# A change to a kernel

A Trainium2 kernel in raw Bass. Each change is traced through the code before it is run; then its result is given, and at the end why.

## The inputs

From the reference program:

~~~python
D_MODEL = 1024
BATCH = 1
SEQ = 1024
DEPTH = 1
GRID_W = 64
CTX_LEN = 256
MIX_DIM = D_MODEL
ATT_DIM = MIX_DIM // 2
CONV_DIM = MIX_DIM - ATT_DIM
HEAD_DIM = 64
N_HEADS = ATT_DIM // HEAD_DIM
NA_ROWS = 8
NA_COLS = 16
CONV_WIDTH = 31
D_FF = 4 * D_MODEL
IN_PROJ_DIM = 3 * ATT_DIM + 2 * CONV_DIM
N_MOD = 6
ROPE_BASE = 10000.0
EPS = 1e-6
MEM_LEN = 256
N_HEADS_MLA = 8
QK_NOPE_DIM = 64
QK_ROPE_DIM = 32
QK_HEAD_DIM = QK_NOPE_DIM + QK_ROPE_DIM
V_HEAD_DIM = 64
Q_LORA_RANK = 3 * D_MODEL // 8
KV_LORA_RANK = D_MODEL // 4
MLA_WIDTH = N_HEADS_MLA * V_HEAD_DIM
CONV_WIDTH_2 = D_MODEL // 2
CONV_K = 3
N_HEADS_MEM = 4
MEM_HEAD_DIM = 128
MEM_WIDTH = N_HEADS_MEM * MEM_HEAD_DIM
N_BRANCH = 3
Q_BLOCK = 128
IN_SIZES = (Q_LORA_RANK, KV_LORA_RANK, QK_ROPE_DIM,
            CONV_WIDTH_2, CONV_WIDTH_2, CONV_WIDTH_2,
            MEM_WIDTH,
            MLA_WIDTH, CONV_WIDTH_2, MEM_WIDTH,
            N_BRANCH * D_MODEL)
IN_WIDTH = sum(IN_SIZES)
def setup_inputs(seed=0):
    out = dict(first_inputs(seed))
    for name, value in second_inputs(seed + 1).items():
        if name != "x":
            out[name + "_2"] = value
    return out
def setup_inputs(seed=0):
    import zlib
    import numpy as np
    out = dict(_drawn_inputs(seed))
    spreads = {}
    factors = {'ctx': 2.682,
     'norm1_g': 8.0,
     'norm2_g': 5.147,
     'dw_bias': 8.0,
     'conv_ln_g': 8.0,
     'conv_ln_b': 8.0,
     'rpb': 6.693,
     'b_gate_2': 4.6,
     'q_norm_g_2': 8.0,
     'kv_norm_g_2': 7.921,
     'q_head_g_2': 8.0,
     'k_head_g_2': 8.0,
     'mem_norm_g_2': 8.0,
     'mem_q_g_2': 8.0,
     'mem_k_g_2': 8.0,
     'conv_b_2': 6.959}
    for name, (base, spread) in spreads.items():
        noise = np.random.default_rng([zlib.crc32(name.encode()), seed]).standard_normal(out[name].shape)
        drawn = base * np.exp(spread * noise) if base else spread * noise
        out[name] = __import__('jax').numpy.asarray(drawn.astype(out[name].dtype))
    for name, factor in factors.items():
        out[name] = (out[name] * factor).astype(out[name].dtype)
    return out
~~~

## The kernel

This version passes the check below. Parts that the changes do not touch are left out, as marked.

~~~python
import collections
import itertools
from contextlib import ExitStack
import numpy as np
import concourse.bass as bass
from concourse import mybir
F32 = mybir.dt.float32
F32R = mybir.dt.float32r
I32 = mybir.dt.int32
ALU = mybir.AluOpType
ACT = mybir.ActivationFunctionType
AX = mybir.AxisListType.X
P = 128
T = 1024
# ... lines 15 to 18 left out
CTX = 256
# ... lines 20 to 22 left out
HEADS = 8
HD = 64
NA_R, NA_C = 8, 16
# ... lines 26 to 28 left out
K_ROWS, K_COLS = 12, 32
# ... lines 30 to 34 left out
NOPE = 64
# ... lines 36 to 42 left out
for _name, _n in [("c", 16), ("b_ada", 48), ("norm1", 8), ("norm2", 8), ("final", 8), ("norm_2", 8),
                  ("memn", 8), ("ln_g", 4), ("ln_b", 4), ("dwb", 4), ("dww", 4 * TAPS), ("b_gate", 24),
                  ("qn", 3), ("kvn", 2), ("qh", 1), ("kh", 1), ("cw", 12), ("cb", 4), ("mq", 1), ("mk", 1),
# ... lines 46 to 60 left out
KINDS = {
# ... lines 62 to 68 left out
    "heads": [("hd", 2 * HEADS), ("mh", 0)],
    "branch": [("br2", 8), ("br0", 8), ("br1", 8)],
}
SHARED = {tag: (kind, stages[:i]) for kind, stages in KINDS.items() for i, (tag, _) in enumerate(stages)}
COUNTS = {f"{tag}_{what}": 1 for tag, _ in KINDS["rms"] for what in ("root", "rs", "spread")} \
# ... lines 74 to 76 left out
def build(nc, x_t, ctx_t, mem_t, w_ada, w_ada_late, units, small, rope_c, rope_s, na_bias, positions, out, x_spill,
          rs_spill, v_spill):
    def sbuf_map():
        at = (nc.sbuf_base + 63) // 64 * 64
        return at, at + 43 * 1024 + 512
    base, arena = sbuf_map()
    def fixed(name, shape, offset, dt=F32):
        return nc.alloc_sbuf_tensor_at(name, [P, *shape], dt, offset=base + offset)
    def place(name, shape, kib, dt=F32):
        return nc.alloc_sbuf_tensor_at(name, [P, *shape], dt, offset=arena + int(kib * 1024))
    KIB = 1024
    w_raw = fixed("w_raw", [2, 1024], 0)
    w_hi = fixed("w_hi", [2, 1024], 8 * KIB, F32R)
    w_lo = fixed("w_lo", [2, 1024], 16 * KIB, F32R)
    tmp = fixed("tmp", [4, T], 24 * KIB)
    ident = fixed("ident", [P], 40 * KIB)
    ones = fixed("ones", [P], 40 * KIB + 512)
    par = fixed("par", [N_SMALL], 41 * KIB)
    der = fixed("der", [N_DERIVED], 41 * KIB + (4 * N_SMALL + 31) // 32 * 32)
    assert 4 * N_SMALL + 32 + 4 * N_DERIVED <= 2 * KIB
    def sp_(name, n=1, k=0):
        return par[:, SMALL[name] + k:SMALL[name] + k + n]
# ... lines 99 to 102 left out
    eps_col = der[:, 107:108]
# ... lines 104 to 108 left out
    ada_buf = [place(f"ada_buf{g}", [KD, HALF], at) for g, at in enumerate([128, 144, 0, 16])]
# ... lines 110 to 121 left out
    q_rot = [place(f"q_rot{j}", [TT, P], at) for j, at in enumerate([165, 169, 173, 33])]
# ... lines 123 to 127 left out
    v_ctx_raw = fixed("v_ctx_raw", [2, CTX], 28 * KIB)
# ... lines 129 to 131 left out
    bias_t = [place("bias0", [2, KEYS], 37)] + [fixed(f"bias{n}", [2, KEYS], (19 + 5 * n) * KIB) for n in range(1, 4)]
# ... lines 133 to 151 left out
    mlp_sums = fixed("mlp_sums", [3, HALF], 24 * KIB)
    mlp_blk = fixed("mlp_blk", [4, HALF], 30 * KIB)
    w_slot5 = fixed("w_slot5", [HALF], 38 * KIB)
    nf_sum = place("nf_sum", [4, T], 64)
    q_h = place("q_h", [HEADS, T], 0)
    k_h = place("k_h", [HEADS, T], 64)
    v2 = place("v2", [TT, HALF], 128)
    q_lat = place("q_lat", [NQL, T], 0)
    lat_sq = place("lat_sq", [NQL + NKVL, T], 12)
    rs1 = place("rs1", [T // 4], 92)
# ... lines 162 to 168 stand in the diff
    angle = [place("angle0", [T], 80), place("angle1", [T], 84), place("angle2", [T], 88)]
    sine_at = place("sine_at", [T], 92)
    kvl_hi = place("kvl_hi", [NKVL, T], 144, F32R)
    kvl_lo = place("kvl_lo", [NKVL, T], 152, F32R)
    sin2 = place("sin2", [T], 160)
    pos_i = nc.alloc_sbuf_tensor_at("pos_i", [P, T], I32, offset=arena + 92 * 1024)
    o_heads = place("o_heads", [4, T], 144)
# ... lines 176 to 178 left out
    z_pad = fixed("z_pad", [T + 2], 28 * KIB)
# ... lines 180 to 187 left out
    far_hi = [place(f"far{n}_hi", [4, HALF], at, F32R) for n, at in ((1, 128), (2, 144), (3, 160))]
    far_lo = [place(f"far{n}_lo", [4, HALF], at, F32R) for n, at in ((1, 136), (2, 152), (3, 168))]
    sums = fixed("sums", [3, HALF], 34 * KIB)
# ... lines 191 to 196 left out
    assert arena + 178 * KIB + 768 <= nc.sbuf_usable_end
    prob = nc.alloc_sbuf_tensor_at("prob", [P, 2, T], F32, offset=base + 24 * KIB)
    prob_t = nc.alloc_sbuf_tensor_at("prob_t", [P, 2, TT, P], F32, offset=base + 32 * KIB)
    prob_odd = place("prob_odd", [2, T], 160)
    region = nc.alloc_psum_tensor("region", [P, 2, T], F32)
    aux = nc.alloc_psum_tensor("aux", [P, T], F32)
# ... lines 203 to 205 left out
    def sem(name):
        tag, _, what = name.partition("_")
        if tag in SHARED:
            name = f"{SHARED[tag][0]}_{what}"
        if name not in sems:
            sems[name] = nc.alloc_semaphore(name)
        return sems[name]
    def reach(e, name, value):
        tag, _, what = name.partition("_")
        if tag in SHARED:
            kind, before = SHARED[tag]
            value = value + sum(COUNTS.get(f"{t}_{what}", n) for t, n in before)
        e.wait_ge(sem(name), value)
# ... lines 219 to 228 left out
        def add(self, name, n=1):
# ... lines 230 to 237 left out
        pe.matmul(dst, wh, xh, start=first, stop=False)
        pe.matmul(dst, wh, xl, start=False, stop=False)
        return pe.matmul(dst, wl, xh, start=False, stop=last)
# ... lines 241 to 292 left out
    def project_tokens(pe, use, xh, xl, nk, tiles, cols, rhs):
        r = use % 2
        wait_region(pe, use)
        for i, t in enumerate(tiles):
# ... lines 297 to 303 left out
    QTR = T // 4
    assert QTR == CTX
    def packed_sums(pe, dst, src, rows=P):
        for q in range(4):
            last = pe.matmul(dst[32 * q:32 * q + 32], ones[0:rows, 0:32], src[:, q * QTR:(q + 1) * QTR], start=True, stop=True)
        return last
    def spread(pe, dst, packed):
        for q in range(4):
            pick = ident[:, 32 * q:32 * q + 1].broadcast_to([P, P])
            last = pe.matmul(dst[:, q * QTR:(q + 1) * QTR], pick, packed, start=True, stop=True)
        return last
    def column_sums(pe, tag, src, nk, width, rows=P, ready=None):
        for k in range(nk):
            reach(pe, f"{tag}_sq", k + 1)
            for lo in range(0, width, HALF):
                n = min(HALF, width - lo)
                last = pe.matmul(aux[0:rows, lo:lo + n], ones[0:rows, 0:rows], src(k)[:, lo:lo + n],
# ... lines 321 to 334 left out
    def rms_act(e, ch, tag, src, nk, width, n, scale_from_ready=None, tmp=tmp, rs=3, root=True):
# ... lines 336 to 342 left out
        if root:
            root_act(e, tag, tmp[:, rs, 0:width], aux[:, 0:width], n, eps_col)
    def root_act(e, tag, dst, src, n, eps):
        e.activation(dst, src, ACT.Sqrt, scale=1.0 / n, bias=eps).then_inc(sem(f"{tag}_root"), 1)
    def inverse_dve(e, tag, k, root):
        reach(e, f"{tag}_root", k)
        e.reciprocal(root, root).then_inc(sem(f"{tag}_rs"), 1)
        reach(e, f"{tag}_rs", k)
    def rms_pe(e, tag, nk, width, tmp=tmp):
        column_sums(e, tag, lambda k: tmp[:, k % 2], nk, width)
    def rms_dve(e, ch, tag, width, tmp=tmp, rs=3):
        inverse_dve(e, tag, 1, tmp[:, rs, 0:width])
    def norm_act(e, ch, tag, nk, width, hi, scale, bias, func=ACT.Identity, tmp=tmp):
# ... lines 356 to 361 left out
    def norm_dve(e, ch, tag, nk, width, src, hi, lo, tmp=tmp, rs=None):
# ... lines 363 to 366 left out
        for k in range(nk):
            if k >= 2:
                reach(e, f"{tag}_lo", k - 1)
            e.tensor_tensor(tmp[:, k % 2, 0:width], src(k), (tmp[:, 3] if rs is None else rs)[:, 0:width], ALU.mult)\
# ... lines 371 to 404 left out
    def ada_mod_dve(e, ch, g):
# ... lines 406 to 408 left out
        bias = sp_("b_ada", 16).rearrange("p (s k) -> p s k", s=2)[:, :, 2 * g:2 * g + 2].unsqueeze(3).broadcast_to([P, 2, 2, 2])
        e.tensor_tensor(made, turned, bias, ALU.add).then_inc(sem("ada_mod"), 1)
        reach(e, "ada_mod", g + 1)
        gain = sp_("norm1", 2, 2 * g).unsqueeze(2).broadcast_to([P, 2, 2])
        ch(e.scalar_tensor_tensor(out=der[:, 64:80].rearrange("p (two k) -> p k two", two=2)[:, 2 * g:2 * g + 2],
                                  in0=two_streams(8 + 2 * g, 2), scalar=1.0, in1=gain, op0=ALU.add, op1=ALU.mult))
    def first_sums_pe(e):
        for k in range(KD):
            reach(e, "r1_sq", k + 1)
            for q in range(4):
                last = e.matmul(aux[32 * q:32 * q + 32, 0:QTR], ones[:, 0:32], tmp[:, k % 2, q * QTR:(q + 1) * QTR],
# ... lines 420 to 427 left out
    def first_norm_dve(e, ch):
# ... lines 429 to 431 left out
        inverse_dve(e, "r1", 1, tmp[:, 3, 0:QTR])
# ... lines 433 to 435 left out
        for k in range(KD):
            if k >= 2:
                reach(e, "n1_lo", k - 1)
            e.tensor_tensor(tmp[:, k % 2], x_sb[:, k], aux[:], ALU.mult).then_inc(sem("n1_nm"), 1)
# ... lines 440 to 445 left out
    def first_pair_pe(e, pos):
# ... lines 447 to 463 left out
        spread(e, aux[:], tmp[:, 3, 0:QTR]).then_inc(sem("r1_spread"), 1)
# ... lines 465 to 475 left out
    def first_act(e):
        root_act(e, "r1", tmp[:, 3, 0:QTR], aux[:, 0:QTR], D, eps_col)
# ... lines 478 to 486 left out
    def constants_dve(e, ch):
        ch(e.memset(eps_col, EPS))
# ... lines 489 to 492 left out
        ch(e.tensor_scalar(qh_s, sp_("qh"), QK ** -0.5, None, ALU.mult))
        ch(e.tensor_tensor(both_g, sp_("final", 8), sp_("norm_2", 8), ALU.mult))
        ch(e.tensor_scalar(mq_s, sp_("mq"), P ** -0.5, None, ALU.mult))
# ... lines 496 to 513 left out
    def late_end_dve(e, ch):
        reach(e, "late_tr", 1)
        turned = late_turned.rearrange("p (n two) -> p n two", two=2)
        ch(e.tensor_tensor(mod_x[:, 16:16 + N_LATE], turned[:, :, 0], sp_("b_ada", N_LATE, 16), ALU.add))
        ch(e.scalar_tensor_tensor(out=a2, in0=mod_x[:, 32:40], scalar=1.0, in1=sp_("norm2", 8), op0=ALU.add, op1=ALU.mult))
    SWAP = [(i + 16) % 32 for i in range(32)]
    def proj1_pe(e, pos):
# ... lines 521 to 531 left out
        def turn_v(j):
# ... lines 533 to 536 left out
            for t in range(TT):
                e.transpose(aux[:, t * P:(t + 1) * P], tmp[:, 2 + j % 2, t * P:(t + 1) * P], ident[:])
# ... lines 539 to 563 left out
    def proj1_act(e, pos, ch):
        def v_out_act(j):
            reach(e, "v_tr", j + 1)
            if j >= 2:
                reach(e, f"v_spill{j % 2}", 16)
            copy(e, v_out[:, j % 2], aux[:].rearrange("p (t c) -> p t c", c=P)).then_inc(sem("v_turned"), 1)
            reach(e, "v_turned", j + 1)
            e.dma_start(v_spill[j].rearrange("(t p) c -> p t c", p=P), v_out[:, j % 2]).then_inc(sem(f"v_spill{j % 2}"), 16)
# ... lines 572 to 666 left out
    class Attention:
        def __init__(self, tag, heads, nkeys, bufs, score, v_of, store, bias=None, extra=None, beside_pe=None, beside_dve=None,
# ... lines 669 to 671 left out
            self.tag, self.n, self.nkeys, self.nkt = tag, heads * TT, nkeys, nkeys // P
# ... lines 673 to 677 left out
        def pe(self, e, pos):
# ... lines 679 to 683 left out
            def turn(i):
# ... lines 685 to 689 left out
                for b in range(self.nkt):
                    last = e.transpose(aux[:, b * P:(b + 1) * P], self.prob[:, i % 2, b * P:(b + 1) * P], ident[:])
# ... lines 692 to 711 left out
        def act(self, e, pos, ch):
# ... lines 713 to 725 left out
            def move(i):
# ... lines 727 to 729 left out
                copy(e, self.prob_t[:, i % 2, 0:self.split], aux[:, 0:self.split * P].rearrange("p (b k) -> p b k", k=P))\
# ... lines 731 to 786 left out
    def na_pe(e, pos):
        assert pos.use % 2 == 0
        def scores(i):
# ... lines 790 to 796 left out
            rows = [slice(0, 64), slice(64, 128)]
# ... lines 798 to 804 left out
            for lo, n in ((0, 8), (8, 4)):
                for s in range(2):
                    at = CTX + lo * K_COLS
# ... lines 808 to 1011 left out
    def ln_act(e, pos, ch):
# ... lines 1013 to 1017 left out
        e.dma_start(pos_i[RR], positions.partition_broadcast(P - NOPE)).then_inc(sem("pos_ld"), 16)
# ... lines 1019 to 1021 left out
    class Joined:
        def __init__(self, a, b):
            self.parts = a, b
        def __getitem__(self, at):
            rows, k, cols = at
            return self.parts[k // 4][rows, k % 4, cols]
# ... lines 1028 to 1060 left out
    def r2_sums_pe(e, h):
        reach(e, "r2_acc", 6)
        reach(e, "r2_sq", 8 + h)
        for q in range(4):
            t = slice(h * HALF + q * P, h * HALF + (q + 1) * P)
            rows = slice(32 * q, 32 * q + 32)
            e.matmul(aux[rows, h * HALF:h * HALF + P], ones[:, 0:32], tmp[:, 2, t], start=True, stop=False)
            last = e.matmul(aux[rows, h * HALF:h * HALF + P], ones[:, 0:32], tmp[:, 1, t], start=False, stop=True)
# ... lines 1069 to 1075 left out
    def out1_dve(e, pos, ch):
# ... lines 1077 to 1107 left out
        def inverse(h):
            inverse_dve(e, "r2", h + 1, tmp[:, 3, h * P:(h + 1) * P])
# ... lines 1110 to 1131 left out
    table_spill = [v_spill[n, 0:HALF].rearrange("(p a) c -> p (a c)", p=P - NOPE) for n in (1, 2)]
    def sine_act(e, which):
        dst = (sine_at, angle[0])[which]
        reach(e, "angle", which + 1)
        e.activation(dst[RR], angle[2][RR], ACT.Sin).then_inc(sem("table"), 1)
        reach(e, "table", which + 1)
        e.dma_start(table_spill[which], dst[RR]).then_inc(sem("pos_ld"), 16)
    def out1_act(e, pos, ch):
# ... lines 1140 to 1156 left out
        def root(h):
            reach(e, "r2_sqmm", h + 1)
            root_act(e, "r2", tmp[:, 3, h * P:(h + 1) * P], aux[:, h * HALF:h * HALF + P], D, eps_col)
# ... lines 1160 to 1177 left out
    def angle_dve(e, ch, step):
        base, turns, rest = (x[RR] for x in angle)
        c1 = 6.28125
        c2 = float(np.float32(np.round((TWO_PI - c1) * 2 ** 21) / 2 ** 21))
# ... lines 1182 to 1185 left out
        if step == 0:
            reach(e, "pos_ld", 16)
            ch(e.tensor_copy(base, pos_i[RR]))
        elif step == 1:
            ch(e.tensor_scalar(base, base, par[RR, SMALL["invf"]:SMALL["invf"] + 1], None, ALU.mult))
        elif n == 0:
            ch(e.tensor_scalar(turns, base, 1.0 / TWO_PI, quarter, ALU.mult, ALU.add))
        elif n == 1:
            ch(e.tensor_scalar(turns, turns, magic, magic, ALU.add, ALU.subtract))
        elif n == 2:
# ... lines 1196 to 1198 left out
        elif n == 3:
            ch(e.scalar_tensor_tensor(out=rest, in0=turns, scalar=-c2, in1=rest, op0=ALU.mult, op1=ALU.add))
        elif n == 4:
            ch(e.scalar_tensor_tensor(out=rest, in0=turns, scalar=-c3, in1=rest, op0=ALU.mult, op1=ALU.add))
        elif n == 5:
            ch(e.tensor_scalar(rest, rest, shift, 3.1415925, ALU.add, ALU.min))
        elif n == 6:
# ... lines 1206 to 1210 left out
    def mlp_pe(e, pos):
# ... lines 1212 to 1239 left out
        for g in range(1, MLP_GROUPS):
            for i in range(2):
                def set_free():
# ... lines 1243 to 1245 left out
                    elif i:
# ... lines 1247 to 1250 left out
    def tiles_pe(e, g):
        c, added, made = tile_chunk(g), 8 * (g - 2), FF_TILES + 8 * g
        near, far = slice(0, HALF), slice(HALF, T)
        def products(d, t, ks):
            at, s, cols = chunk_of(c + d)
            wh, wl = w_hi[at, s, cols], w_lo[at, s, cols]
# ... lines 1257 to 1285 left out
    def mlp_act(e, pos, ch, high):
# ... lines 1287 to 1349 left out
        for d in range(KD):
# ... lines 1351 to 1358 left out
            e.activation(nf_sum[:, 1 if d else 3], x1[:, d], ACT.Square, scale=sp_("final", 1, d)).then_inc(sem("nf_sq"), 1)
# ... lines 1360 to 1436 left out
    nf_a, nf_b = tmp[:, 3, 0:QTR], tmp[:, 3, QTR:2 * QTR]
    def nf_sums_pe(e):
        reach(e, "nf_acc", 14)
        packed_sums(e, aux[:, 0:QTR], nf_sum[:, 2]).then_inc(sem("nf_sqmm"), 1)
        packed_sums(e, aux[:, HALF:HALF + QTR], nf_sum[:, 3]).then_inc(sem("nf_sqmm"), 1)
# ... lines 1442 to 1477 left out
    def nf_dve(e, pos, ch):
        reach(e, "nf_sqmm", 2)
        e.tensor_scalar(nf_a, aux[:, 0:QTR], 1.0 / D, EPS, ALU.mult, ALU.add).then_inc(sem("nf_a"), 1)
        reach(e, "nf_a", 1)
        e.scalar_tensor_tensor(out=nf_b, in0=nf_a, scalar=EPS * D, in1=aux[:, HALF:HALF + QTR],
                               op0=ALU.mult, op1=ALU.add).then_inc(sem("nf_b"), 1)
        inverse_dve(e, "nf", 1, nf_b)
# ... lines 1485 to 1491 left out
    RR = slice(NOPE, P)
    LATS = NQL + NKVL
    lat_sums = {"rq": (range(NQL), aux[:, 0:QTR]), "rk": (range(NQL, LATS), aux[:, HALF:HALF + QTR])}
    lat_scale = place("lat_scale", [2, QTR], 94)
    def lat_pe(e, pos):
        def sums(tag):
            blocks, dst = lat_sums[tag]
            reach(e, "lat_sq", blocks[-1] + 1)
            for q in range(4):
                for i in blocks:
                    last = e.matmul(dst[32 * q:32 * q + 32], ones[:, 0:32], lat_sq[:, i, q * QTR:(q + 1) * QTR],
# ... lines 1503 to 1508 left out
        for i, (n, k) in enumerate(LAGGED):
# ... lines 1510 to 1524 left out
            elif n == 1:
# ... lines 1526 to 1538 left out
    def lat_act(e, pos, ch):
        def root(n, tag, blocks):
            reach(e, f"{tag}_mm", 1)
            root_act(e, tag, lat_scale[:, n], lat_sums[tag][1], P * blocks, eps_col)
# ... lines 1543 to 1555 left out
        norm_act(e, ch, "nq", NQL, T, ql_hi, lambda k: sp_("qn", 1, k), None)
# ... lines 1557 to 1559 left out
        copy(e, k_pe[RR], region[RR, use % 2]).then_inc(free[use % 2], 1)
        norm_act(e, ch, "nk", NKVL, T, kvl_hi, lambda k: sp_("kvn", 1, k), None)
    def lat_dve(e, pos, ch):
        r = RR
# ... lines 1564 to 1568 left out
        ch(e.memset(q_table[0:NOPE], 1.0))
        ch(e.tensor_copy(q_table[NOPE:QK], cos2[NOPE:QK]))
# ... lines 1571 to 1574 left out
        inverse_dve(e, "rq", 1, lat_scale[:, 0])
        reach(e, "rq_spread", 1)
        norm_dve(e, ch, "nq", NQL, T, lambda k: q_lat[:, k], ql_hi, ql_lo, rs=pv_flat)
        inverse_dve(e, "rk", 1, lat_scale[:, 1])
        reach(e, "rk_spread", 1)
        norm_dve(e, ch, "nk", NKVL, T, lambda k: kv_lat[:, k], kvl_hi, kvl_lo, rs=pv_flat)
    def k_turn_dve(e, ch, h):
        r, step = RR, h - 1
        if step == 0:
            ch(e.tensor_scalar(k_turned[r], k_pe[r], sp_("khr")[r], None, ALU.mult))
        elif step == 1:
            ch(e.stream_shuffle(tmp[r, 1], k_turned[r], SWAP))
        elif step == 2:
            ch(e.tensor_tensor(tmp[r, 1], tmp[r, 1], sin2[r], ALU.mult))
        elif step == 3:
            ch(e.tensor_tensor(k_turned[r], k_turned[r], cos2[r], ALU.mult))
        elif step == 4:
            ch(e.tensor_tensor(k_turned[r], k_turned[r], tmp[r, 1], ALU.add))
    class Head:
        def __init__(self, unit, off, last_of_unit, x, nk, m, rows, made, dst, finish, ready=None, before=None,
                     width=T):
            self.unit, self.off, self.last_of_unit, self.x, self.nk, self.m = unit, off, last_of_unit, x, nk, m
            self.rows, self.made, self.dst, self.finish, self.ready, self.before = rows, made, dst, finish, ready, before
            self.width = width
            self.packed = width == T
# ... lines 1600 to 1615 stand in the diff
                reach(e, f"{tag}_sq", h + 1)
                if h >= 2:
                    reach(e, f"{tag}_root", h - 1)
                rows, bank, width = self.heads[h].rows, (h % 2) * HALF, self.heads[h].width
                src = tmp[0:rows, 2 + h % 2]
                if self.wide:
                    for a in range(2):
                        for q in range(4):
                            at = (2 * q + a) * P
                            last = e.matmul(aux[32 * q:32 * q + 32, bank:bank + P], half_ones[0:rows, a], src[:, at:at + P],
                                            start=(a == 0), stop=(a == 1))
                elif self.heads[h].packed:
                    last = packed_sums(e, aux[:, bank:bank + QTR], src, rows)
                else:
                    last = e.matmul(aux[:, bank:bank + width], ones[0:rows], src[:, 0:width], start=True, stop=True)
                last.then_inc(sem(f"{tag}_ss"), 1)
            def spread_scale(h):
                if self.heads[h].packed:
# ... lines 1634 to 1636 left out
                    spread(e, pv_flat, self.scale_at[:, h % 2]).then_inc(sem(f"{tag}_spread"), 1)
            for h, head in enumerate(self.heads):
# ... lines 1639 to 1644 left out
                if h >= 2 and not self.wide:
                    spread_scale(h - 2)
            n = len(self.heads)
            sums(n - 1)
            if not self.wide:
                spread_scale(n - 2)
            if meanwhile:
                meanwhile()
            if not self.wide:
                spread_scale(n - 1)
        def act(self, e, pos, ch):
            tag = self.tag
# ... lines 1657 to 1672 stand in the diff
                    e.wait_ge(unit_done, head.unit + 1)
                else:
                    parts += 1
                    reach(e, f"{tag}_part", parts)
                if h >= 2:
                    reach(e, f"{tag}_ss", h - 1)
                if head.before:
                    head.before(e, h)
# ... lines 1681 to 1684 left out
                s = min(head.made, head.rows)
                e.activation(tmp[0:s, 2 + h % 2, 0:head.width], head.dst[0:s], ACT.Square).then_inc(sem(f"{tag}_sq"), 1)
            root(len(self.heads) - 1)
        def dve(self, e, pos, ch, beside=None):
            tag = self.tag
            def finish(h):
                packed = self.heads[h].packed
                if self.wide:
                    self.reach_wide(e, h)
                elif packed:
                    reach(e, f"{tag}_spread", sum(x.packed for x in self.heads[:h + 1]))
                rs = self.wide[h % 3] if self.wide else pv_flat if packed else self.scale_at[:, h % 2]
                self.heads[h].finish(e, ch, self.heads[h].dst, rs)
                e.sem_inc(sem(f"{tag}_sc"), 1)
# ... lines 1699 to 1705 stand in the diff
                    beside(e, ch, h)
            for h in range(len(self.heads) - late, len(self.heads)):
                finish(h)
    def scaled(gain, rows=P):
        def finish(e, ch, dst, rs):
            ch(e.scalar_tensor_tensor(out=dst[0:rows], in0=dst[0:rows], scalar=gain[0:rows], in1=rs[0:rows],
                                      op0=ALU.mult, op1=ALU.mult))
        return finish
    def q_finish(e, ch, dst, rs):
# ... lines 1715 to 1734 stand in the diff
        for g in range(4):
            use = pos.next_use()
            last = project_tokens(e, use, kvl_hi, kvl_lo, NKVL, range(2 * g, 2 * g + 2), HALF,
                                  lambda w, k: w[:, s, k * HALF:(k + 1) * HALF])
            last.then_inc(unit_done if g == 3 else sem("uv_part"), 1)
    def uv_act(e, pos, ch):
        for g in range(4):
            use = pos.next_use()
            reach(e, "hd_sc", 2 * HEADS - 1 if g == 3 else HEADS + 4)
# ... lines 1744 to 1749 left out
            if g == 1:
                reach(e, "hd_sc", HEADS + 1)
                e.wait_ge(unit_done, UNIT0["uv"])
                copy(e, q_hi[:, 0], q_h[:, 0]).then_inc(sem("qk_hi"), 1)
                copy(e, k_hi[:, 0], k_h[:, 0]).then_inc(sem("qk_hi"), 1)
    assert UNIT0["uv"] % 2 == 1
    q_hi = fixed("q_hi", [2, T], 8 * KIB, F32R)
    k_hi = fixed("k_hi", [2, T], 16 * KIB, F32R)
    q_lo = place("q_lo", [HEADS, T], 0, F32R)
    k_lo = place("k_lo", [HEADS, T], 64, F32R)
    MLA_N = HEADS * TT // 2
    probs = [prob, prob_odd]
    def mla_pe(e, pos):
# ... lines 1763 to 1775 left out
        def turn(i, s):
            reach(e, "mla_prob", 2 * i + s + 1)
            for half in range(2):
                if s or i:
                    reach(e, "mla_pt", 4 * i + 2 * s + half - 1)
                for b in range(4 * half, 4 * half + 4):
                    last = e.transpose(aux[:, b * P:(b + 1) * P], probs[i % 2][:, s, b * P:(b + 1) * P], ident[:])
# ... lines 1783 to 1802 left out
    def mla_act(e, pos, ch):
# ... lines 1804 to 1814 left out
        def move(i, s, half):
# ... lines 1816 to 1818 left out
            copy(e, prob_t[:, s, 4 * half:4 * half + 4], aux[:, half * HALF:half * HALF + HALF].rearrange("p (b k) -> p b k", k=P))\
                .then_inc(sem("mla_pt"), 1)
        for i in range(MLA_N + 1):
# ... lines 1822 to 1826 left out
            if i < MLA_N:
                exps(i, 1)
                h = i // 4 + 1
                if i % 4 == 0 and h < HEADS:
                    hi(h, q_h, q_hi)
                if i % 4 == 1 and h < HEADS:
                    hi(h, k_h, k_hi)
        pos.use += 2 * MLA_N
    def mla_dve(e, pos, ch):
        def low(h, n):
            full, high, below = ((q_h, q_hi, q_lo), (k_h, k_hi, k_lo))[n]
# ... lines 1838 to 1852 left out
        def store(i):
            h = i // 4
            rows = slice(64 * (h % 2), 64 * (h % 2) + 64)
            reach(e, "mla_summed", 2 * i + 2)
            for s in range(2):
                t = 2 * (i % 4) + s
                last = e.tensor_copy(o_heads[rows, h // 2, t * P:(t + 1) * P], pv[64 * s:64 * s + 64, i % 2, 0:P])
# ... lines 1860 to 1865 left out
        for i in range(MLA_N + 2):
# ... lines 1867 to 1874 left out
            if i < MLA_N:
                maxes(i, 1)
                h = i // 4 + 1
                if i % 4 == 1 and h < HEADS:
                    low(h, 0)
                if i % 4 == 2 and h < HEADS:
# ... lines 1881 to 1883 left out
    turned = [aux[:], pv_flat]
# ... lines 1885 to 1903 left out
    def gate_dve(e, pos, ch, tag, src=None):
# ... lines 1905 to 1926 left out
    def branch_act(e, pos, ch, b, behind=None):
        u0 = UNIT0[f"br{b}"]
        for p in range(4):
            for dd in range(2):
# ... lines 1931 to 1934 left out
                e.activation(tmp[:, dd], region[:, use % 2], ACT.Sigmoid, bias=sp_("b_gate", 1, 8 * b + 2 * p + dd))\
# ... lines 1936 to 1939 left out
    def branch_dve(e, pos, ch, b, first=False, behind=None, ahead=None):
# ... lines 1941 to 1963 left out
    far_f32 = fixed("far_f32", [4, HALF], 32 * KIB)
# ... lines 1965 to 1978 left out
    def far_lows_dve(e, tag, sums_at, k):
        far_hi, far_lo = sums_at
        for n, (which, slot) in enumerate(FAR_ORDER):
# ... lines 1982 to 1988 left out
    def far_act(e, tag, sums_at, k):
        for n, (which, slot) in enumerate(FAR_ORDER):
            reach(e, f"{tag}_made", 3 * k + n + 1)
            copy(e, sums_at[0][which][:, k], far_f32[:, slot]).then_inc(sem(f"{tag}_hi"), 1)
    def last_sum_dve(e, ch, tag, sums_at, ks=range(4)):
# ... lines 1994 to 2013 left out
    def beside_branch_dve(e, ch, p):
# ... lines 2015 to 2017 left out
        elif p == 2:
            last_sum_dve(e, ch, "far", br_far)
    def beside_branch_act(e, p):
# ... lines 2021 to 2023 left out
        elif p == 3:
# ... lines 2025 to 2032 left out
    class Pair:
        def __init__(self, chunk, number, blocks, diff, loads, banks, before, x_sums, tag, work):
            self.c, self.n, self.blocks, self.diff, self.loads = chunk, number, blocks, diff, loads
            self.banks, self.before, self.tag, self.work = banks, before, tag, work
# ... lines 2037 to 2050 left out
    def add_pair_chunks(pair, free_of, ends=(None, None)):
# ... lines 2052 to 2054 left out
        for j, (src, load, step) in enumerate([(a11, l11, None), (a11, None, s + 3), (a21, None, s + 2), (pair.diff, None, s + 1),
# ... lines 2056 to 2070 left out
    set_x = (aux[:, 0:HALF], aux[:, HALF:], region[:, 1, 0:HALF])
# ... lines 2072 to 2074 left out
    def tile_bank(g, d):
        if d % 2 == 0:
            return pv_flat
        return aux[:] if g % 2 else region[:, 0]
# ... lines 2079 to 2118 left out
    wide_banks = [(aux[:, 0:HALF], aux[:, HALF:], pv[:, 0]), (region[:, 0, 0:HALF], region[:, 0, HALF:], region[:, 1, 0:HALF])]
# ... lines 2120 to 2137 left out
    def pair_pe(e, pair, banks_free=None):
        for j in range(7):
            e.wait_ge(chunk_ready, pair.done(j))
            if j == 0 and pair.before is not None:
                e.wait_ge(second_sum, pairs[pair.before].summed(5))
                e.wait_ge(near_end, pair.before + 1)
# ... lines 2144 to 2157 left out
            at, s, cols = chunk_of(pair.c + j)
            wh, wl = w_hi[at, s, cols], w_lo[at, s, cols]
# ... lines 2160 to 2167 left out
    def part_pe(e, pos, c):
# ... lines 2169 to 2171 left out
        at, s, cols = chunk_of(c)
        wh, wl = w_hi[at, s, cols], w_lo[at, s, cols]
# ... lines 2174 to 2181 left out
    def highs_act(e):
        def high(upto):
            while high.next < min(upto, N_CHUNKS):
                c, at = chunks[high.next], chunk_of(high.next)
# ... lines 2186 to 2191 left out
                copy(e, w_hi[at], c.src).then_inc(sem("chunk_hi"), 1)
# ... lines 2193 to 2237 left out
    def mlp_blocks_sp(e):
        for s, u, half, freed in block_loads:
            if freed is not None:
                e.wait_ge(chunk_ready, freed + 1)
            elif s == 5:
# ... lines 2243 to 2246 left out
    def chunks_pool(e):
        for pair in cv_pairs:
            pair_pool(e, pair)
        for p, pair in enumerate(br_pairs):
# ... lines 2251 to 2300 left out
    def cv_dve(e, pos, ch):
# ... lines 2302 to 2304 left out
        for j in range(4):
            w = lambda k: sp_("cw", 1, 3 * j + k)
# ... lines 2307 to 2320 left out
            ch(e.tensor_scalar(res, z_pad[:, 0:T], w(0), sp_("cb", 1, j), ALU.mult, ALU.add))
# ... lines 2322 to 2347 left out
    def last_branch_act(e, pos, high):
        for p in range(4):
            pair = br_pairs[p]
            bias = [sp_("b_gate", 1, 8 + 2 * p + dd) for dd in range(2)]
# ... lines 2352 to 2386 left out
    mem_scale = head_scale
    tmp_m = place("tmp_m", [4, CTX], 80)
    mem_heads = Heads("mh", [
        Head(UNIT0["mkq"] + h, 0, True, (h2_hi, h2_lo), KD, P, P, P, q_mem[:, h], scaled(mq_s)) for h in range(MH)
    ] + [
        Head(UNIT0["mkq"] + MH + h, 0, True, (hm_hi, hm_lo), KD, P, P, P, m_k[:, h], scaled(sp_("mk")),
# ... lines 2393 to 2402 left out
    def mem_sums_pe(e):
        reach(e, "mem_sum", 2 * KD - 1)
        e.matmul(aux[:, 0:CTX], ones[:], mem_sum[:, 0], start=True, stop=True).then_inc(sem("mem_mm"), 1)
# ... lines 2406 to 2439 left out
    def x3_dve(e, ch, j):
        reach(e, f"x3_ld{j // 4}", 32 if j < 4 else 16)
        ch(e.scalar_tensor_tensor(out=x3[:, j], in0=x3[:, j], scalar=sp_("final", 1, j), in1=rs1_again[:],
# ... lines 2443 to 2447 left out
    def out2_act(e, pos, ch):
        e.wait_ge(chunk_done, LAST_PAIR_END)
        for h in range(2):
            e.dma_start(x3[:, 4 * h:4 * h + 4], x_spill[:, 4 * h:4 * h + 4]).then_inc(sem(f"x3_ld{h}"), 16)
            if h == 0:
                e.dma_start(rs1_again[:], rs_spill.rearrange("q t -> (q t)").partition_broadcast(P)).then_inc(sem("x3_ld0"), 16)
# ... lines 2454 to 2478 left out
    with nc.Block() as block:
        @block.sync
        def _(sp):
# ... lines 2482 to 2529 left out
                sp.sem_inc(raw_loaded[s], 16 * SKIPPED_UNITS // 2)
                sp.wait_ge(chunk_ready, slot_free(s))
                load(UNIT0["lat"] + s, s)
            sp.wait_ge(chunk_done, mlp_pairs[-1].done(6))
            sp.dma_start(sin2[RR], table_spill[0]).then_inc(sem("pos_ld"), 16)
            sp.dma_start(cos2[RR], table_spill[1]).then_inc(sem("pos_ld"), 16)
            load_range(UNIT0["lat"] + 2, UNIT0["uk"])
# ... lines 2537 to 2542 stand in the diff
                    load(u, u % 2)
            load_range(UNIT0["uk"] + 6, UNIT0["cv"])
            for u in range(UNIT0["cv"], UNIT0["br1"] + 2):
                if u - UNIT0["cv"] in (2, 3):
                    sp.wait_ge(unit_done, UNIT0["cv"])
                else:
# ... lines 2549 to 2561 left out
        def _(pool):
# ... lines 2563 to 2575 left out
            pool.memset(ones[:], 1.0).then_inc(sem("consts"), 1)
# ... lines 2577 to 2594 left out
            reach(pool, "mla_scored", HEADS * TT)
# ... lines 2596 to 2603 left out
        def _(act):
# ... lines 2605 to 2612 left out
            act.activation(silu_wide[:].rearrange("p k (n two) -> p k n two", two=2),
                           sp_("c", 16).rearrange("p (k two) -> p k two", two=2).unsqueeze(2).broadcast_to([P, KD, 16, 2]),
# ... lines 2615 to 2621 left out
            rms_act(act, ch, "rc", lambda k: ctx_sb[:, k], KD, CTX, D, rs=2)
# ... lines 2623 to 2641 left out
            reach(act, "hd_sc", 2 * HEADS)
# ... lines 2643 to 2646 left out
            root_act(act, "rm", tmp_m[:, 3], aux[:, 0:CTX], D, eps_col)
            norm_act(act, ch, "nm", KD, CTX, hm_hi, lambda k: sp_("memn", 1, k), None, tmp=tmp_m)
# ... lines 2649 to 2667 left out
        def _(dve):
# ... lines 2669 to 2672 left out
            rms_dve(dve, ch, "rc", CTX, rs=2)
            norm_dve(dve, ch, "nc", KD, CTX, lambda k: ctx_sb[:, k], hc_hi, hc_lo, rs=tmp[:, 2])
# ... lines 2675 to 2753 left out
def _pad(a, width=1024):
    return np.concatenate([a, np.zeros((*a.shape[:-1], width - a.shape[-1]), np.float32)], axis=-1)
def _features(v):
    return np.ascontiguousarray(v.reshape(-1, P).T)
def _weight_units(a):
# ... lines 2759 to 2764 left out
    for g in range(8):
        tiles = _blocks(w2[HALF * g:HALF * (g + 1)], 4, P)
        parts += [w1[4 * g:4 * g + 4], np.concatenate([tiles[0::2], tiles[1::2]], axis=-1)]
    at = np.cumsum([0, 384, 256, 32, 512, 512, 512, 512, 512, 512, 512, 3072])
    col = lambda i: w_in2[:, at[i]:at[i + 1]]
    pe_cols = np.concatenate([np.zeros((1024, NOPE), np.float32), col(2), col(2)], axis=1)
    parts += [_blocks(col(0), 8, P), _blocks(col(1), 8, P), _blocks(pe_cols, 8, P)]
    uq = a["w_uq_2"][0].reshape(384, HEADS, QK)
    uq = np.concatenate([uq, uq[:, :, 80:96], uq[:, :, 64:80]], axis=2).reshape(384, HEADS * P)
    uq = _blocks(uq, NQL, P)
    parts += [_pad(np.concatenate(list(uq[i:i + 2]), axis=-1))[None] for i in (0, 2, 4, 6)]
    ukv = a["w_ukv_2"][0].reshape(256, HEADS, 128)
    uk = np.concatenate([ukv[:, :, 0:64], np.zeros((256, HEADS, ROPE), np.float32)], axis=2).reshape(256, HEADS * QK)
    uk = _blocks(uk, NKVL, QK)
    parts += [_pad(np.concatenate(list(uk[i:i + 3]), axis=-1))[None] for i in (0, 3, 6)]
    parts.append(_blocks(np.ascontiguousarray(ukv[:, :, 64:128]).reshape(256, 512), NKVL, 512))
    r = _blocks(col(10), 8, P)
    def branch(b, w):
        br = _blocks(w[0], 4, P)
        out = []
        for p in range(4):
            out += [r[8 * b + 2 * p], r[8 * b + 2 * p + 1], np.concatenate([br[2 * p], br[2 * p + 1]], axis=-1)]
# ... lines 2787 to 2797 left out
    parts.append(np.stack(cvs, axis=1).reshape(16, P, 1024))
    parts.append(branch(1, a["w_br_conv_2"]))
    parts.append(_blocks(a["w_out_2"][0], 8, P))
    return np.concatenate(parts)
def _late_modulation(w):
    return np.ascontiguousarray(w[:, 2048:].reshape(KD, P, 32, P).transpose(2, 1, 0, 3)).reshape(32, P, 1024)
def _small(a):
    rows = lambda v: np.concatenate([v.reshape(-1), np.zeros(P - v.size, np.float32)])[:, None]
    invf = (np.float32(10000.0) ** (-np.arange(0, ROPE, 2, dtype=np.float32) / np.float32(ROPE))).astype(np.float32)
    inv_col, sign_col = np.zeros((P, 1), np.float32), np.zeros((P, 1), np.float32)
    inv_col[NOPE:, 0] = np.concatenate([invf] * 4)
    sign_col[NOPE:, 0] = ([-1.0] * 16 + [1.0] * 16) * 2
    qh, kh = a["q_head_g_2"].reshape(-1), a["k_head_g_2"].reshape(-1)
    c2 = np.stack([a["c"].reshape(KD, P), a["c_ctx"].reshape(KD, P)], axis=-1)
    cols = {
        "c": c2.transpose(1, 0, 2).reshape(P, 16), "b_ada": _features(a["b_ada"][0]),
        "norm1": _features(a["norm1_g"][0]), "norm2": _features(a["norm2_g"][0]), "final": _features(a["final_g"]),
        "norm_2": _features(a["norm_g_2"][0]), "memn": _features(a["mem_norm_g_2"][0]),
        "ln_g": _features(a["conv_ln_g"][0]), "ln_b": _features(a["conv_ln_b"][0]), "dwb": _features(a["dw_bias"][0]),
# ... lines 2817 to 2823 stand in the diff
    }
    return np.ascontiguousarray(np.concatenate([cols[n] for n in SMALL], axis=1))
def _tokens(x):
    return np.ascontiguousarray(x.T.reshape(KD, P, -1).transpose(1, 0, 2))
def _grid_tables():
    n = HD // 4
    inv = (np.float32(10000.0) ** (-np.arange(n, dtype=np.float32) / np.float32(n))).astype(np.float32)
    t = np.arange(T)
    pos = np.stack([t // W_GRID, t % W_GRID]).astype(np.float32)
    ang = (pos[:, None, :] * inv[None, :, None]).astype(np.float32).astype(np.float64)
    c, s = np.cos(ang), np.sin(ang)
    c = np.concatenate([c, c], axis=1).reshape(64, T)
    s = np.concatenate([-s, s], axis=1).reshape(64, T)
    return np.concatenate([c, c]).astype(np.float32), np.concatenate([s, s]).astype(np.float32)
def _window_bias(rpb):
    out = np.empty((HEADS // 2, 2, 3, P, 2, K_ROWS, K_COLS), np.float32)
    for rb in range(2):
        for n, cb in enumerate([0, 1, 3]):
# ... lines 2842 to 2847 left out
            rows = np.where(inside, kr - qr + NA_R - 1, 0)
            cols = np.where(inside, kc - qc + NA_C - 1, 0)
            for h in range(HEADS):
                b = np.where(inside, rpb[h][rows, cols], np.float32(-1.0e30))
                out[h // 2, rb, n, :, h % 2] = b.reshape(P, K_ROWS, K_COLS)
    return out.reshape(-1, P, 2, WIN)
def kernel(**inputs):
# ... lines 2855 to 2872 left out
    v_spill = nc.dram_tensor("v_spill", (4, T, P), F32).ap()
    build(nc, *args, out, spill, rs_spill, v_spill)
# ... lines 2875 to 2877 left out
~~~

## The check

Each version is built for the chip and then run in the instruction-level simulator with its race detector on. The run must end, and the outputs must be finite and agree with the reference within bounds. A version can fail by a data race, a semaphore race, a deadlock, NaN or inf, wrong values, a read of memory that it has not written, or a refusal by the build. The simulator fills memory that was never written with NaN and refuses most reads of bytes that still belong to an earlier tile.

## Change 1, to the kernel above

~~~diff
--- before.py
+++ after.py
@@ -162,7 +162,7 @@
     q_table = place("q_table", [T], 88)
     ql_hi = place("ql_hi", [NQL, T], 64, F32R)
     ql_lo = place("ql_lo", [NQL, T], 76, F32R)
-    k_turned = place("k_turned", [T], 92)
+    k_turned = place("k_turned", [T], 32)
     kv_lat = place("kv_lat", [NKVL, T], 128)
     k_pe = place("k_pe", [T], 136)
     cos2 = place("cos2", [T], 164)
@@ -1600,16 +1600,19 @@
     class Heads:
         def __init__(self, tag, heads, scale, wide=None):
             self.tag, self.heads, self.scale_at, self.wide = tag, heads, scale, wide
+        def factors(self, h):
+            return self.scale_at[:, h % 4] if self.wide else self.scale_at[:, h % 2]
         def spread_sp(self, e, h):
             reach(e, f"{self.tag}_rs", h + 1)
+            line = v_spill[0, 8 * h:8 * h + 8]
+            e.dma_start(line, self.scale_at[0:P:16, h % 4]).then_inc(sem("wide_st"), 16)
             if h >= 3:
                 reach(e, f"{self.tag}_sc", h - 2)
-            line = v_spill[0, 8 * h:8 * h + 8]
-            e.dma_start(line, self.scale_at[0:P:16, h % 2, 0:P]).then_inc(sem("wide_st"), 16)
             reach(e, "wide_st", 16 * (h + 1))
-            e.dma_start(self.wide[h % 3][:], line.rearrange("a c -> (a c)").partition_broadcast(P)).then_inc(sem(f"wide_ld{h % 2}"), 16)
+            e.dma_start(self.wide[h % 3][:], line.rearrange("a c -> (a c)").partition_broadcast(P)).then_inc(sem(f"wide_ld{h % 3}"), 16)
         def reach_wide(self, e, h):
-            reach(e, f"wide_ld{h % 2}", 16 * (h // 2 + 1))
+            moved = len([k for k in range(HEADS, h + 1) if k % 3 == h % 3])
+            reach(e, f"wide_ld{h % 3}", 16 * (h // 3 + 1 + moved))
         def pe(self, e, pos, meanwhile=None):
             tag = self.tag
             def sums(h):
@@ -1657,16 +1660,17 @@
             parts = 0
             def root(h):
                 reach(e, f"{tag}_ss", h + 1)
-                if h >= 2:
-                    if self.wide:
-                        self.reach_wide(e, h - 2)
-                    elif self.heads[h - 2].packed:
+                if self.wide:
+                    if h >= 4:
+                        reach(e, "wide_st", 16 * (h - 3))
+                elif h >= 2:
+                    if self.heads[h - 2].packed:
                         reach(e, f"{tag}_spread", sum(x.packed for x in self.heads[:h - 1]))
                     else:
                         reach(e, f"{tag}_sc", h - 1)
                 bank = (h % 2) * HALF
                 n = P if self.wide else QTR
-                root_act(e, tag, self.scale_at[:, h % 2, 0:n], aux[:, bank:bank + n], self.heads[h].rows, eps_col)
+                root_act(e, tag, self.factors(h), aux[:, bank:bank + n], self.heads[h].rows, eps_col)
             for h, head in enumerate(self.heads):
                 use = pos.next_use()
                 if head.last_of_unit:
@@ -1699,7 +1703,7 @@
             late = 2 if self.wide else 1
             for h in range(len(self.heads)):
                 pos.next_use()
-                inverse_dve(e, tag, h + 1, self.scale_at[:, h % 2, 0:P if self.wide else QTR])
+                inverse_dve(e, tag, h + 1, self.factors(h))
                 if h >= late:
                     finish(h - late)
                 if beside:
@@ -1715,20 +1719,22 @@
         scaled(qh_s)(e, ch, dst, rs)
         ch(e.tensor_tensor(dst, dst, q_table[:], ALU.mult))
     def k_finish(e, ch, dst, rs):
-        scaled(sp_("kh"), NOPE)(e, ch, dst, rs)
-        ch(e.tensor_tensor(dst[RR], k_turned[RR], rs[RR], ALU.mult))
+        scaled(sp_("kh"))(e, ch, dst, rs)
+    def k_last(e, h):
+        reach(e, "hd_sc", HEADS)
     def k_before(e, h):
         e.activation(tmp[NOPE:QK, 2 + h % 2], k_pe[NOPE:QK], ACT.Square).then_inc(sem("kpe_sq"), 1)
     half_ones = place("half_ones", [2, 32], 178.5)
     head_scale = fixed("head_scale", [2, QTR], 24 * KIB)
+    head_factors = fixed("head_factors", [4, P], 24 * KIB)
     qk_heads = Heads("hd", [
         Head(UNIT0["uq"] + h // 2, (h % 2) * NQL * P, h % 2 == 1, (ql_hi, ql_lo), NQL, P, QK, P, q_h[:, h], q_finish,
              ready=(lambda e, k: reach(e, "nq_lo", k + 1)) if h == 0 else None) for h in range(HEADS)
     ] + [
         Head(UNIT0["uk"] + h // 3, (h % 3) * NKVL * QK, h % 3 == 2 or h == HEADS - 1, (kvl_hi, kvl_lo), NKVL, QK, QK, NOPE,
              k_h[:, h], k_finish, ready=(lambda e, k: reach(e, "nk_lo", k + 1)) if h == 0 else None,
-             before=k_before if h < 2 else None) for h in range(HEADS)
-    ], head_scale, wide=[place(f"head_wide{n}", [T], at) for n, at in enumerate([168, 172, 140])])
+             before=k_before if h < 2 else k_last if h == HEADS - 2 else None) for h in range(HEADS)
+    ], head_factors, wide=[place(f"head_wide{n}", [T], at) for n, at in enumerate([168, 172, 140])])
     def uv_pe(e, pos):
         e.wait_ge(unit_split, UNIT0["uv"] + 1)
         s = UNIT0["uv"] % 2
@@ -2537,6 +2543,8 @@
             loads = iter(range(UNIT0["uk"], UNIT0["uk"] + 6))
             for h in range(2 * HEADS):
                 qk_heads.spread_sp(sp, h)
+                if h >= HEADS:
+                    sp.dma_start(k_h[RR, h - HEADS], k_turned[RR]).then_inc(sem(f"wide_ld{h % 3}"), 16)
                 if h in (2, 4, 6, 8, 11, 14):
                     u = next(loads)
                     sp.wait_ge(unit_split, u - 1)
@@ -2817,7 +2825,7 @@
         "dww": a["dw_kernel"][0].reshape(TAPS, 4, P).transpose(2, 1, 0).reshape(P, 4 * TAPS),
         "b_gate": _features(a["b_gate_2"][0]), "qn": _features(a["q_norm_g_2"][0]), "kvn": _features(a["kv_norm_g_2"][0]),
         "qh": rows(np.concatenate([qh, qh[80:96], qh[64:80]])),
-        "kh": rows(kh),
+        "kh": rows(np.concatenate([kh[:NOPE], np.ones(P - NOPE, np.float32)])),
         "khr": rows(np.concatenate([np.zeros(NOPE, np.float32), kh[NOPE:], kh[NOPE:]])),
         "cw": a["conv_w_2"][0].reshape(3, 4, P).transpose(2, 1, 0).reshape(P, 12), "cb": _features(a["conv_b_2"][0]),
         "mq": rows(a["mem_q_g_2"]), "mk": rows(a["mem_k_g_2"]), "invf": inv_col, "sign": sign_col,
~~~

### Trace

1. The hunks in order.
- `k_turned` moves from arena 92 KiB to 32 KiB. It spans 32..36 KiB and is used on rows 64..127.
- `Heads` gains `factors` (four slots when wide). `spread_sp` stores before its `_sc` wait. `wide_ld` goes from two semaphores to three, and `reach_wide` adds a term `moved`.
- `root` in the wide case waits on `wide_st` from h = 4, in place of `reach_wide(h - 2)`.
- `inverse_dve` takes `self.factors(h)`.
- `k_finish` scales all 128 rows. `k_last` is new. `head_factors` [4, 128] sits at fixed 24 KiB.
- The sync queue copies `k_turned[RR]` into `k_h[RR, h - HEADS]` for h = 8..15, counted on `wide_ld{h % 3}`.
- `kh` gets ones in rows 64..127.

2. Factor slots. `head_factors` is 4 x 128 x 4 = 2048 bytes, the same bytes as `head_scale` [2, 256]. At h = 4, Scalar writes slot 0 after `wide_st` >= 16*(4-3) = 16, which means store 0 has landed. At h = 15 it waits for 16*12 = 192, which is store 11, the last user of slot 3. Each store is issued only after the previous store's full count, because `reach(e, "wide_st", 16 * (h + 1))` stands between them on the queue. No partial count from a later store can meet an earlier threshold. Vector's reciprocal in the slot precedes the store through `_rs` >= h+1.

3. Wide slots. Load h into `wide[h % 3]` waits for `_sc` >= h-2 when h >= 3, so finish(h-3) is over. At h = 3 the count is 1, after finish(0). For h = 0..2 the slots are fresh. The store now precedes this wait, but it writes its own rows 8h..8h+7 of `v_spill[0]`, 8 rows of 128, matching the 8 source partitions of `0:P:16`. The sine tables are in `v_spill[1]` and `[2]`.

4. Counts on `wide_ld`. For h = 2, 5, 8, 11, 14 on semaphore 2: h = 2 waits for 16, h = 5 for 32. At h = 8 the list is {8}, so 16*(3+1) = 64: three loads and one copy. At h = 11 it is 16*(4+2) = 96, at h = 14 16*(5+3) = 128. For h = 15 on semaphore 0: loads 0,3,6,9,12,15 and copies 9,12,15 give 9*16 = 144, and the formula gives 16*(5+1+3) = 144. Could increments from h+3 fill an unfinished count for h? Load h+3 waits for `_sc` >= h+1, which comes after finish(h) and its `reach_wide(h)`. The load and copy of one h share the semaphore, but the wait needs their full sum. The Trainium skill's DMA page warns of shared counts in flight; here the sum covers both.

5. Copy of the turned rows. `k_turn_dve` steps 0..4 belong to h = 1..5 through `step = h - 1`. The copy at h = 8 follows `_rs` >= 9, incremented by Vector after those steps. The destination `k_h[RR, 0]` at 64 KiB lies over `ql_hi`. `_rs` 9 implies `_ss` 9, hence PE sums issued after the query products, and PE matmuls complete in order. `k_h[RR, 6]` at 88 KiB lies over `q_table`. At h = 14, `_rs` >= 15 follows finish(11) on Vector, so every `q_finish` is done. Scalar's own write of `k_h[0:64, 6]` lost the ordering that `reach_wide(h - 2)` gave, and `k_last` restores it with `reach(e, "hd_sc", HEADS)` at exactly head index 6.

6. Arithmetic of `k_finish`. Rows 0..63 are dst * kh * rs. Rows 64..127 are turned * 1.0 * rs, with the gain column now ones there. That is the former value. `scaled` reads rows 0..127 of dst: the lower half from Scalar and the upper half from the DMA, awaited by `reach_wide`. The squares use `s = min(head.made, head.rows)` = 64 rows, so the upper half is not squared early. Heads 8 and 9 still run `k_before`.

7. Who owns arena 32..36 KiB during the head stage? The placement of `h2_hi` and `h2_lo` is left out, so the printed map has to constrain it. Both are named in `mem_heads` as `(h2_hi, h2_lo), KD`, so each spans KD = 8 blocks of T, 8 x 4 KiB = 32 KiB. The `KINDS` order puts `mh` after `hd`, so their input must survive the head stage.

8. Occupied at that stage: `q_h` 0..32, `k_h` 64..96 (with `ql_hi`, `ql_lo`, `q_table` beneath), `v2` 128..144 (over the dead `kv_lat`, and over `k_pe` 136..140 and `head_wide2` 140..144), `kvl_hi` 144..152, `kvl_lo` 152..160, `sin2` 160..164, `cos2` 164..168, `head_wide0` and `head_wide1` 168..176. `half_ones` is at 178.5. Below the arena, 0..24 KiB is weight slots and 24..40 is `tmp`. What remains is 32..64 and 96..128, exactly 64 KiB, plus a 2.5 KiB scrap at 176. Two live 32 KiB tensors fill those holes entirely. So 32..36 KiB is block 0 of `h2_hi` or `h2_lo`. The old 92 KiB place fits this picture: it was the last block of `k_h`, consumed in place by head 7.

9. Could h2 be dead or refilled after the head stage? The DRAM spills printed are `x_spill`, `rs_spill`, `v_spill` and the tables. `x_spill` comes back only in `out2_act`, as `x3`. No printed line reloads h2. The left-out lines could in principle do so, but nothing printed points that way.

10. Following the overwrite. At h = 1 Vector runs `ch(e.tensor_scalar(k_turned[r], k_pe[r], ...))` into rows 64..127 of 32..36 KiB. The latent products that read h2 precede it in PE order: `hd_ss` must be met before the inverse, and it follows them. So this first overwrite is ordered and finite, and the later readers in the memory queries stand far behind on semaphores. They would multiply half of feature block 0 by turned keys instead of h2. `cw`, the gates and the memory queries would all be off by amounts far over a rounding difference.

11. Weighing. The semaphore rework closes in steps 2 to 5, and the operands are legal. The one place that does not close is the new address of `k_turned`, where the capacity sum leaves no unowned 4 KiB. The overwritten data is finite and the accesses appear ordered, so the forecast is wrong values rather than a race. The doubt left is the unprinted placement of h2.

Verdict before the run: it gives wrong values (chance of passing: 24 in 100).

### Result

The version read memory that it had not written, or went out of bounds.

~~~text
RuntimeError: Attempt to read data for sbuf tensor h2_lo_101 (id: 58) accessed memory that's potentially conflicting with
  - k_turned_124 (line 86, 
~~~

## Trying a fix

Step 7 found it. The message reports `h2_lo` read where `k_turned` conflicts: the 32..36 KiB placement overlies block 0 of a tensor that `mem_heads` still needs. The message is cut after `(line 86,`. The fix returns to 92 KiB and lets head 7 consume `k_turned` directly.

~~~diff
--- before.py
+++ after.py
@@ -163,5 +163,5 @@
     ql_hi = place("ql_hi", [NQL, T], 64, F32R)
     ql_lo = place("ql_lo", [NQL, T], 76, F32R)
-    k_turned = place("k_turned", [T], 32)
+    k_turned = place("k_turned", [T], 92)
     kv_lat = place("kv_lat", [NKVL, T], 128)
     k_pe = place("k_pe", [T], 136)
@@ -1612,5 +1612,5 @@
             e.dma_start(self.wide[h % 3][:], line.rearrange("a c -> (a c)").partition_broadcast(P)).then_inc(sem(f"wide_ld{h % 3}"), 16)
         def reach_wide(self, e, h):
-            moved = len([k for k in range(HEADS, h + 1) if k % 3 == h % 3])
+            moved = len([k for k in range(HEADS, min(h + 1, 2 * HEADS - 1)) if k % 3 == h % 3])
             reach(e, f"wide_ld{h % 3}", 16 * (h // 3 + 1 + moved))
         def pe(self, e, pos, meanwhile=None):
@@ -1721,4 +1721,7 @@
     def k_finish(e, ch, dst, rs):
         scaled(sp_("kh"))(e, ch, dst, rs)
+    def k_finish_last(e, ch, dst, rs):
+        scaled(sp_("kh"), NOPE)(e, ch, dst, rs)
+        ch(e.tensor_tensor(dst[RR], k_turned[RR], rs[RR], ALU.mult))
     def k_last(e, h):
         reach(e, "hd_sc", HEADS)
@@ -1733,5 +1736,6 @@
     ] + [
         Head(UNIT0["uk"] + h // 3, (h % 3) * NKVL * QK, h % 3 == 2 or h == HEADS - 1, (kvl_hi, kvl_lo), NKVL, QK, QK, NOPE,
-             k_h[:, h], k_finish, ready=(lambda e, k: reach(e, "nk_lo", k + 1)) if h == 0 else None,
+             k_h[:, h], k_finish if h < HEADS - 1 else k_finish_last,
+             ready=(lambda e, k: reach(e, "nk_lo", k + 1)) if h == 0 else None,
              before=k_before if h < 2 else k_last if h == HEADS - 2 else None) for h in range(HEADS)
     ], head_factors, wide=[place(f"head_wide{n}", [T], at) for n, at in enumerate([168, 172, 140])])
@@ -2544,5 +2548,5 @@
             for h in range(2 * HEADS):
                 qk_heads.spread_sp(sp, h)
-                if h >= HEADS:
+                if HEADS <= h < 2 * HEADS - 1:
                     sp.dma_start(k_h[RR, h - HEADS], k_turned[RR]).then_inc(sem(f"wide_ld{h % 3}"), 16)
                 if h in (2, 4, 6, 8, 11, 14):
~~~

At 92 KiB only block 7 of `k_h` overlaps. Seven copies feed heads 0 to 6, and each finish waits for its copy, so the in-place finish of head 7 comes after every read of `k_turned`. The last count becomes 16*(5+1+2) = 128, matching six loads and two copies. The old product avoids a self-copy and a foreign-owned read. The main risk is a second fault in the reworked semaphores or in left-out users of them. Chance of passing: 84 in 100.

The patched version passed the check.

The run confirms that the fault is cured. It did not test the four other hunks apart, and no chip ran it. "Step 7 found it" is loose: step 7 asked who owns the bytes, and step 8 gave the answer. "only block 7 of `k_h` overlaps" is false: `lat_scale`, `rs1`, `sine_at` and `pos_i` also lie there. The printed uses of `lat_scale`, `sine_at` and `pos_i` are earlier; those of `rs1` are left out. Seven of eight copies stay; the last gives way to the old Vector product.

## Why change 1 failed

The deciding rule comes from the check: most reads of bytes that another tile holds are refused, before outputs are compared. Before the change, the turned rows shared bytes with the last block of `k_h`, and its finish was their last reader.

A chip would be harmed (not run): it has no owner check, and half of one block of low parts would be turned keys, finite and far too large.

The trace in hindsight. The location was reached; the outcome was not. Step 11 reads "The overwritten data is finite and the accesses appear ordered, so the forecast is wrong values rather than a race." It weighed wrong values against a race only and assumed that the simulator lets a stale tile be read. The printed check says that it "refuses most reads of bytes that still belong to an earlier tile", and the message shows that this also covers two raw tensors placed on the same bytes, with the read made through the older name. Step 10 had the same gap: it followed the products to their values as though the read were allowed. It also listed `cw` among the values that would be off; `cw` is the convolution weight in the `par` columns, read by `sp_("cw", 1, 3 * j + k)`, and does not depend on h2.

Steps 7 to 9 left the tile as "block 0 of `h2_hi` or `h2_lo`"; the message names `h2_lo`. Its placement is left out, so that the block is block 0 rests on the sum in step 8. Their sum of free space recounts correctly, and so do the counts in steps 2 and 4. The patched version passed with the semaphore rework kept, apart from the one copy dropped from the last count, and no second fault showed.

To carry over. When a change moves a hand-placed SBUF tensor, list every tensor still to be read whose bytes it covers. If a write through the new name comes before a read through the old one, and the bytes are not rewritten through the old name in between, expect this checker to refuse most such reads, even where the order is sound and the values finite.
